# A change to a kernel

A Trainium2 kernel in raw Bass. Each change is traced through the code before it is run; then its result is given, and at the end why.

## The inputs

From the reference program:

~~~python
D_MODEL = 1024
BATCH = 1
SEQ = 1024
DEPTH = 1
MEM_LEN = 256
D_MIX = D_MODEL
SB_HEAD_DIM = 64
SB_WIDTH = D_MIX // 2
SB_HEADS = SB_WIDTH // SB_HEAD_DIM
POOL_WIDTH = D_MIX - SB_WIDTH
POOL_WINDOWS = (2, 4, 8, 16)
POOL_GROUPS = len(POOL_WINDOWS)
POOL_GROUP_DIM = POOL_WIDTH // POOL_GROUPS
IN_COLS = 3 * SB_WIDTH + POOL_WIDTH
Q_BLOCK = 128
MEM_HEADS = 4
MEM_HEAD_DIM = D_MODEL // MEM_HEADS
D_FF = 256 * ((8 * D_MODEL // 3 + 255) // 256)
FFN_RESIDUAL_WEIGHT = 0.5
EPS = 1e-6
kernel_name = "hybrid_stickbreaking_pool_macaron_layer"
_drawn_inputs = setup_inputs
def setup_inputs(seed: int = 0) -> dict:
    key = jax.random.key(seed)
    ks = jax.random.split(key, 24)
    def dense(k, shape, fan_in):
        return jax.random.normal(k, shape, jnp.float32) * fan_in ** -0.5
    def gain(k, shape):
        return 1.0 + 0.02 * jax.random.normal(k, shape, jnp.float32)
    L, D = DEPTH, D_MODEL
    return {
        "x": jax.random.normal(ks[0], (BATCH, SEQ, D), jnp.float32),
        "mem": jax.random.normal(ks[1], (BATCH, MEM_LEN, D), jnp.float32),
        "ffn1_norm": gain(ks[2], (L, D)),
        "ffn1_w_gate": dense(ks[3], (L, D, D_FF), D),
        "ffn1_w_up": dense(ks[4], (L, D, D_FF), D),
        "ffn1_w_down": dense(ks[5], (L, D_FF, D), D_FF),
        "mix_norm": gain(ks[6], (L, D)),
        "w_in": dense(ks[7], (L, D, IN_COLS), D),
        "w_pool": dense(ks[8], (L, POOL_GROUPS, POOL_GROUP_DIM, POOL_GROUP_DIM), POOL_GROUP_DIM),
        "pool_scale": gain(ks[9], (L, POOL_WIDTH)),
        "w_out": dense(ks[10], (L, D_MIX, D), D_MIX),
        "mem_q_norm": gain(ks[11], (L, D)),
        "mem_kv_norm": gain(ks[12], (L, D)),
        "mem_w_q": dense(ks[13], (L, D, D), D),
        "mem_w_kv": dense(ks[14], (L, D, 2 * D), D),
        "mem_w_o": dense(ks[15], (L, D, D), D),
        "ffn2_norm": gain(ks[16], (L, D)),
        "ffn2_w_gate": dense(ks[17], (L, D, D_FF), D),
        "ffn2_w_up": dense(ks[18], (L, D, D_FF), D),
        "ffn2_w_down": dense(ks[19], (L, D_FF, D), D_FF),
        "final_norm": gain(ks[20], (D,)),
    }
def setup_inputs(seed=0):
    import zlib
    import numpy as np
    out = dict(_drawn_inputs(seed))
    spreads = {}
    factors = {'ffn1_norm': 6.43,
     'mix_norm': 4.202,
     'pool_scale': 5.936,
     'mem_q_norm': 8.0,
     'mem_kv_norm': 8.0,
     'ffn2_norm': 22.798,
     'final_norm': 8.691}
    for name, (base, spread) in spreads.items():
        noise = np.random.default_rng([zlib.crc32(name.encode()), seed]).standard_normal(out[name].shape)
        drawn = base * np.exp(spread * noise) if base else spread * noise
        out[name] = __import__('jax').numpy.asarray(drawn.astype(out[name].dtype))
    for name, factor in factors.items():
        out[name] = (out[name] * factor).astype(out[name].dtype)
    return out
~~~

## The kernel

This version passes the check below. Parts that the changes do not touch are left out, as marked.

~~~python
from contextlib import ExitStack
import concourse.bass as bass
from concourse import mybir
ALU = mybir.AluOpType
ACT = mybir.ActivationFunctionType
F32 = mybir.dt.float32
F32R = mybir.dt.float32r
AX_X = mybir.AxisListType.X
P = 128
HALF = 512
EPS = 1e-6
POOL_WINDOWS = (2, 4, 8, 16)
PAD = max(POOL_WINDOWS)
def layer_program(nc, x, mem, ffn1_norm, ffn1_w_gate, ffn1_w_up, ffn1_w_down, mix_norm, w_in, w_pool,
                  pool_scale, w_out, mem_q_norm, mem_kv_norm, mem_w_q, mem_w_kv, mem_w_o,
                  ffn2_norm, ffn2_w_gate, ffn2_w_up, ffn2_w_down, final_norm, out):
    _, SEQ, D = x.shape
    MEM = mem.shape[1]
    F = ffn1_w_gate.shape[2]
    DC = D // P
    TC = SEQ // P
# ... lines 22 to 25 left out
    SBW = D // 2
    HEADS = SBW // 64
# ... lines 28 to 31 left out
    NG = len(POOL_WINDOWS)
# ... lines 33 to 35 left out
    assert D == 1024 and SEQ == 2 * HALF and PAIRS == 11 and MC == 2
    ctx = ExitStack()
    with ctx:
        def sb(name, shape, dt=F32, into=ctx):
            return into.enter_context(nc.sbuf_tensor(name, shape, dt))
        def sem(name):
            return ctx.enter_context(nc.semaphore(name))
        ARENA = 220
        def at(kib, name, shape, dt=F32):
            with ExitStack() as scope:
                if kib:
                    sb(f"gap_{name}", [P, kib * 256], F32, scope)
                return sb(name, shape, dt, scope)
        def laid(kib, *sets):
            made = {}
            for tensors in sets:
                place = kib
                for n, shape, dt in tensors:
                    made[n] = at(place, n, shape, dt)
# ... lines 55 to 61 left out
        xT = at(0, "xT", [P, DC, SEQ])
        raw_in = [at(32, "gate_raw", [P, 2, DC, P]), at(40, "up_raw", [P, 2, DC, P])]
        st = at(48, "st", [P, 3, HALF])
        ORDER = (1, 6, 7, 2, 5, 4, 3)
        w_hi, w_lo = {}, {}
        for n, p in enumerate(ORDER):
            w_hi[p] = at(54 + 4 * n, f"w_hi{p}", [P, QC, P], F32R)
            w_lo[p] = at(56 + 4 * n, f"w_lo{p}", [P, QC, P], F32R)
        w_hi[8] = at(102, "w_hi8", [P, QC, P], F32R)
        w_lo[8] = at(104, "w_lo8", [P, QC, P], F32R)
        made_in = []
        for n, tag in enumerate(("gate", "up")):
            made_in.append({k: at(82 + 10 * n + 2 * i, f"{tag}_{k}", [P, HALF])
                            for i, k in enumerate(("c11", "s1", "s6", "s65", "s7"))})
        xn_tmp = at(102, "xn_tmp", [P, 2, HALF])
        gain_rows = at(102, "gain_rows", [5 * DC + NG, P])
        diag = at(106, "diag", [P, HALF])
        t_hi, t_lo = {}, {}
        for k, place in (("B11", 108), ("T2", 124), ("T1", 140), ("T4", 156), ("T3", 172), ("B21", 188), ("B22", 204)):
            t_hi[k] = at(place, f"{k}_hi", [P, QC, HALF], F32R)
            t_lo[k] = at(place + 8, f"{k}_lo", [P, QC, HALF], F32R)
        RIGHT1 = {1: "B11", 2: "B21", 3: "B22", 4: "T4", 5: "T1", 6: "T2", 7: "T3"}
        b_keep = [at(172, "b_keep0", [P, DC, HALF]), at(140, "b_keep1", [P, DC, HALF])]
        b12_hi = at(156, "b12_hi", [P, QC, HALF], F32R)
        b12_lo = at(164, "b12_lo", [P, QC, HALF], F32R)
        t_tmp = [{k: at(40 + 2 * n, f"t_tmp_{k}", [P, HALF]) for n, k in enumerate(("T1", "T3", "T2", "T4"))},
                 {"T1": diag, "T3": made_in[0]["s65"], "T2": made_in[1]["s65"], "T4": made_in[1]["s6"]}]
        x_rows = at(140, "x_rows", [P, TC, D])
        sr_hi = at(32, "sr_hi", [P, 4, HALF], F32R)
        sr_lo = at(40, "sr_lo", [P, 4, HALF], F32R)
        tr_hi = at(48, "tr_hi", [P, 4, HALF], F32R)
        tr_lo = at(56, "tr_lo", [P, 4, HALF], F32R)
        sum_ring = at(64, "sum_ring", [P, 3, HALF])
        piece = {k: at(place, f"piece_{k}", [P, 6, HALF]) for k, place in (
            ("A11", 108), ("B11", 120), ("B12", 132), ("B22", 144), ("A12", 156), ("A21", 172),
            ("A22", 184), ("B21", 196))}
        t2 = at(208, "t2", [P, 6, HALF])
        y_row = at(70, "y_row", [P, 2, D])
        y_sq = at(78, "y_sq", [P, D])
# ... lines 101 to 106 stand in the diff
        neg = at(69, "neg", [P, 2 * P], F32R)[:, 0:P]
        r1 = laid(70,
                    [("wa_hi", [P, 2, DC, P], F32R), ("wa_lo", [P, 2, DC, P], F32R),
                     ("wa_raw", [P, 2, DC, P], F32)],
                    [("q_stack", [P, 2, SEQ], F32R), ("k_hi2", [P, 2, SEQ], F32R),
                     ("k_lo2", [P, 2, SEQ], F32R)],
                    [("wb_hi", [P, 2, DC, P], F32R), ("wb_lo", [P, 2, DC, P], F32R),
                     ("wb_raw", [P, 2, DC, P], F32)])
        r2 = laid(172,
                    [("v_all", [P, TC, SBW], F32)],
                    [("memT_hi", [P, DC, MEM], F32R), ("memT_lo", [P, DC, MEM], F32R),
                     ("mem_rows", [P, MC, D], F32), ("mem_tmp", [P, 2, MEM], F32),
                     ("mem_sq", [P, D], F32)],
                    [("mq_hi", [P, DC, HALF], F32R), ("mq_lo", [P, DC, HALF], F32R)])
        r3 = laid(204,
                    [("pooled", [P, NG, SEQ], F32)],
                    [("beta", [P, 4, SEQ], F32)],
                    [("mk_hi", [P, DC, MEM], F32R), ("mk_lo", [P, DC, MEM], F32R)])
        r4 = laid(32,
                    [("rest", [P, 3, SEQ], F32),
                     ("aT", [P, AT_BLOCKS, 2 * P], F32)],
                    [("mv_hi", [P, MC, D], F32R), ("mv_lo", [P, MC, D], F32R),
                     ("prob", [P, 2, HT, MEM], F32),
                     ("pT_hi", [P, MC, HALF], F32R), ("pT_lo", [P, MC, HALF], F32R)])
        with ExitStack() as scope:
            sb("gap_pool", [P, 32 * 256], F32, scope)
            for n, shape, dt in (
                    ("u", [P, PAD + SEQ], F32), ("s0", [P, PAD + SEQ], F32), ("s1", [P, PAD + SEQ], F32),
# ... lines 135 to 159 left out
        x_sq = sb("x_sq", [P, TC])
# ... lines 161 to 164 left out
        fstat = sb("fstat", [P, 8, TC])
        q_spill_hi = nc.dram_tensor("q_spill_hi", [SBW, SEQ], F32).ap()
        q_spill_lo = nc.dram_tensor("q_spill_lo", [SBW, SEQ], F32).ap()
        k_spill_hi = nc.dram_tensor("k_spill_hi", [SBW, SEQ], F32).ap()
        k_spill_lo = nc.dram_tensor("k_spill_lo", [SBW, SEQ], F32).ap()
        h_spill = nc.dram_tensor("h_spill", [2, F, HALF], F32).ap()
        ps = ctx.enter_context(nc.psum_tensor("ps", [P, 8, HALF], F32))
# ... lines 172 to 174 left out
        s_x_in = [sem(f"s_x_in{t}") for t in range(TC)]
# ... lines 176 to 296 left out
        adds_before = [sum(len(a) for a in ADDS_2[:g]) for g in range(15)]
        ADDS_ALL = adds_before[14]
        def added(r, g, j):
            return ADDS_ALL * r + adds_before[g] + max(n for n, a in enumerate(ADDS_2[g]) if a[0] == j) + 1
        def added_last(r, g, j, into):
            before = [h for h in range(g) if (j, into) in ADDS_2[h]]
            if not before:
                return ADDS_ALL * r
            return ADDS_ALL * r + adds_before[before[-1]] + ADDS_2[before[-1]].index((j, into)) + 1
        product_of = [steps2[first_of[g]][1] for g in range(14)]
        group_of = [(g // 7 + (product_of[g] in (5, 3, 2))) % 2 for g in range(14)]
        on_group = [max([h for h in range(g) if group_of[h] == group_of[g]], default=None) for g in range(14)]
        def bank2(g, j):
            return j if group_of[g] == 0 else 4 + (j + 1) % 4
        def stepped(r, e, j=3):
            return 4 * (STEPS * r + e) + j + 1
        a_in = [sem("a_in0"), sem("a_in1")]
        a_hi, a_lo = sem("a_hi"), sem("a_lo")
        a_half = sem("a_half")
        a_out, a_ehi, a_free = sem("a_out"), sem("a_ehi"), sem("a_free")
        s_wsum, s_pooled, s_pads, s_pchain, s_dchain = (
            sem("s_wsum"), sem("s_pooled"), sem("s_pads"), sem("s_pchain"), sem("s_dchain"))
        s_wp_in, s_wp_hi, s_wp = sem("s_wp_in"), sem("s_wp_hi"), sem("s_wp")
        s_pl_hi, s_pl = sem("s_pl_hi"), sem("s_pl")
        s_spill = [sem("s_spill0"), sem("s_spill1")]
        s_stack = [sem("s_stack0"), sem("s_stack1")]
        s_z, s_sig, s_scan = sem("s_z"), sem("s_sig"), sem("s_scan")
# ... lines 324 to 330 stand in the diff
        b_out, b_ehi, b_free = sem("b_out"), sem("b_ehi"), sem("b_free")
        s_mem_in, s_mem_sq, s_mem_chain, s_mem_scaled = (
            sem("s_mem_in"), sem("s_mem_sq"), sem("s_mem_chain"), sem("s_mem_scaled"))
        s_memT_ps, s_memT_tmp, s_memT_hi, s_memT = (
            sem("s_memT_ps"), sem("s_memT_tmp"), sem("s_memT_hi"), sem("s_memT"))
        s_S, s_mx, s_nmx, s_exp, s_rinv, s_prob = (
            sem("s_S"), sem("s_mx"), sem("s_nmx"), sem("s_exp"), sem("s_rinv"), sem("s_prob"))
        s_pT_ps, s_pT_hi, s_pT = sem("s_pT_ps"), sem("s_pT_hi"), sem("s_pT")
        s_fin_in, s_yT, s_ysq, s_fvar, s_fchain, s_fstd, s_y = (
            sem("s_fin_in"), sem("s_yT"), sem("s_ysq"), sem("s_fvar"), sem("s_fchain"), sem("s_fstd"), sem("s_y"))
        s_out = [sem("s_out0"), sem("s_out1")]
        XN3_FIRST = 1
        Y_BANK = (0, 2, 4, 6, 0, 2, 4, 6)
        BC_BANK = (6, 7, 6, 3, 2, 3, 2, 7)
        TOT_BANK = {2: 0, 3: 1, 4: 0, 5: 1, 6: 0, 7: 1}
        X_BY_ACT, X_BANKS = (6, 7, 4, 5), (1, 3, 4, 5)
        SQ_ORDER = {3: (5, 4, 6, 7, 0, 1, 2, 3)}
        def tok(half):
            return slice(half * HALF, (half + 1) * HALF)
        def cols(w, n):
            return w[:, n * P:(n + 1) * P].rearrange("(c p) m -> p c m", p=P)
        def wide_cols(w, n):
            rows = slice((n % 2) * D // 2, (n % 2 + 1) * D // 2)
            return w[rows, (n // 2) * 2 * P:(n // 2 + 1) * 2 * P].rearrange("(e p) m -> p e m", p=P)
        def wide(buf, slot):
            return buf[:, slot].rearrange("p c m -> p (c m)").rearrange("p (e m) -> p e m", m=2 * P)
        def plain(ap):
# ... lines 358 to 364 left out
        for half in range(2):
# ... lines 366 to 372 left out
        for n, (kind, j) in enumerate(A_TILES):
# ... lines 374 to 376 left out
            if kind == "v":
                a_work.append(("wide", n, k))
                parts = range(TC) if j % 2 else ()
# ... lines 380 to 397 left out
        for kind, _, _ in a_units:
# ... lines 399 to 401 left out
        for k, (kind, j, part) in enumerate(a_units):
            if kind == "v":
                bank = (part + 4) % TC
# ... lines 405 to 413 left out
        b_source = {"out0": w_out[0], "out1": w_out[0], "mk": mem_k, "q0": mem_w_q[0], "q1": mem_w_q[0],
                    "o0": mem_w_o[0], "o1": mem_w_o[0]}
        def tiles(kind, lo, hi):
            return [("tile", kind, j) for j in range(lo, hi)]
        def xn_steps(q, lo, hi):
            return [("xn", q, c) for c in range(lo, hi)]
        B_STEPS = tiles("out0", 0, 1) + [("mem_rms",)] + tiles("out0", 1, 3) + [("memT",)] + tiles("out0", 3, DC)
        for j in range(0, DC, 2):
            B_STEPS += tiles("mk", j, j + 1) + [("tot", 4)] * (j == 0) + tiles("mk", j + 1, j + 2)
            B_STEPS += tiles("out1", j, j + 1) + [("bc", 4)] * (j == 0)
            B_STEPS += tiles("mv", j, j + 2) + xn_steps(4, j, j + 1)
            B_STEPS += tiles("out1", j + 1, j + 2) + xn_steps(4, j + 1, j + 2)
# ... lines 426 to 429 left out
            B_STEPS += [("S", 0, h)] + tiles("q1", HD * h, HD * h + 1) + [("T", 0, h)]
            B_STEPS += tiles("q1", HD * h + 1, HD * (h + 1)) + [("PV", 0, h)]
        for h in range(MHEADS):
            B_STEPS += [("S", 1, h)] + tiles("o0", HD * h, HD * h + 1) + [("T", 1, h)]
            B_STEPS += tiles("o0", HD * h + 1, HD * (h + 1)) + [("PV", 1, h)]
        B_STEPS += tiles("o1", 0, 1) + [("tot", 6)] + tiles("o1", 1, 2) + [("bc", 6)]
        for j in range(2, DC - 2):
            B_STEPS += xn_steps(6, 2 * j - 4, 2 * j - 2) + tiles("o1", j, j + 1)
        B_STEPS += [("ffn",)] + tiles("o1", DC - 2, DC)
        B_TILES = [step for step in B_STEPS if step[0] == "tile"]
        b_tile = {step: n for n, step in enumerate(B_TILES)}
        ADDS = ("out0", "out1", "o0", "o1")
        b_first, b_hi_of, n_units, n_hi = {}, {}, 0, 0
        for step in B_STEPS:
            b_first[step] = n_units
            made = {"PV": HD, "tile": 1}.get(step[0], 0)
            if step[:2] == ("tile", "mv"):
                made = MC * (step[2] % 2)
            for k in range(n_units, n_units + made):
                b_hi_of[k] = n_hi
                n_hi += step[0] == "PV" or step[1] not in ADDS
            n_units += made
        def pv_step(w):
            return ("PV", w // MHEADS, w % MHEADS)
        M = HEADS * TC
        W = M // 2
        turns_before = [0]
        for m in range(M):
            i = 2 * PAIR_ORDER[m % TC // 2] + m % 2
            turns_before.append(turns_before[-1] + i // 4 + 1)
        def tile_at(m):
# ... lines 461 to 466 stand in the diff
            i, first = tile_at(m)[1], (z_bank[-1][1] % 4 if m else 0)
            z_bank.append((first, first + i // 4 + 1))
            z_free_after.append(max([holds.get(b, -1) + 1 for b in range(*z_bank[m])]))
            holds.update((b, m) for b in range(*z_bank[m]))
        assert all(end <= 4 for _, end in z_bank)
        def turns(m):
            i = tile_at(m)[1]
            return [(turns_before[m] + n, 4 + (turns_before[m] + n) % 3, 4 * n, min(4 * n + 4, i + 1))
                    for n in range(i // 4 + 1)]
        def aT_part(buf, m, lo_, hi_):
            first = AT_FIRST[tile_at(m)[1] // 2]
            return buf[:, first + lo_:first + hi_, (m % 2) * P:(m % 2 + 1) * P]
        STICK_LAG, TURN_LAG, VALUE_LAG = 1, 3, 6
        def next_splits(m, p):
            if m == NM - 1:
                return ()
            return (p,)
        EARLY = {5: 0, 4: 1, 3: 2}
        def adds_behind(r, e):
            g = max([g for g in range(13) if last_of[g] + (3 if g == 11 else 4) <= e], default=None)
            if g is None:
                return []
            n = e - last_of[g] - (3 if g == 11 else 4)
            at_once = 4 if g == 11 or (r == 1 and g == 12) else 2
            return [(g, *a) for a in ADDS_2[g][at_once * n:at_once * (n + 1)]]
        block = ctx.enter_context(nc.Block())
        @block.sync
        def _(sp):
# ... lines 495 to 510 left out
            def piece_load(r, name, kh, first, end):
# ... lines 512 to 514 left out
                rows = slice(f * P, (f + end - first) * P)
                src = (DOWN_W[r][rows, a * HALF:(a + 1) * HALF] if name[0] == "A" else h_spill[1 - b, rows, :])
# ... lines 517 to 575 left out
            for t in range(HT, TC):
# ... lines 577 to 579 left out
            def stack_load(h):
                if h < 2:
                    sp.wait_ge(a_out, a_done[h - 2])
                else:
                    sp.wait_ge(s_z, TC * (h - 1))
                if h in (0, HEADS - 2):
                    for slot in range(2):
                        sp.wait_ge(s_spill[slot], 32 * (2 * SBW // P - (2 if h == 0 else 0)))
                rows = slice(64 * h, 64 * (h + 1))
                for to, lower, upper in ((q_stack, q_spill_hi, q_spill_lo), (k_hi2, k_spill_hi, k_spill_hi),
                                         (k_lo2, k_spill_lo, k_spill_lo)):
                    sp.dma_start(plain(to[0:64, h % 2]), lower[rows, :]).then_inc(s_stack[h % 2], 16)
                    sp.dma_start(plain(to[64:P, h % 2]), upper[rows, :]).then_inc(s_stack[h % 2], 16)
            for n in range(len(A_TILES) + 4):
# ... lines 594 to 596 left out
                for k, (kind, j, half) in enumerate(a_units[:A_PROJ]):
                    if n >= 4 and n != 5 and kind in ("q", "k") and (
# ... lines 599 to 602 left out
                        sp.dma_start(to_hi[j * P:(j + 1) * P, tok(half)],
                                     plain(stage_hi[:, slot])).then_inc(s_spill[slot], 16)
                        sp.dma_start(to_lo[j * P:(j + 1) * P, tok(half)],
# ... lines 606 to 617 left out
            for h in range(1, HEADS):
                stack_load(h)
            sp.wait_ge(s_z, M)
            for n, (_, kind, j) in enumerate(B_TILES):
# ... lines 622 to 627 left out
                if n == 1:
                    sp.wait_ge(s_o, W)
# ... lines 630 to 639 left out
            for t in range(TC):
                sp.wait_ge(s_y, t + 1)
                sp.dma_start(out[0, t * P:(t + 1) * P, :], y_row[:, t % 2, :]).then_inc(s_out[t % 2], 16)
            for slot in range(2):
                sp.wait_ge(s_out[slot], 16 * TC // 2)
        @block.gpsimd
        def _(pool):
# ... lines 647 to 699 left out
            def sum_squares(q, c):
                nth = DC * (q - 2) + c
                total = ssq[:, tok(q % 2)]
                if c == 0:
                    return
                pool.wait_ge(s_sq, nth + 1)
# ... lines 706 to 709 left out
                else:
                    pool.wait_ge(s_ssq, nth)
                    pool.tensor_tensor(total, total, sq[:, nth % 2], ALU.add).then_inc(s_ssq, 1)
# ... lines 713 to 725 left out
            for g, w in enumerate(POOL_WINDOWS):
# ... lines 727 to 730 left out
                while step < w:
                    dst = (s0, s1)[k % 2]
                    ins = pool.tensor_tensor(dst[:, PAD:], src[:, PAD:], src[:, PAD - step:PAD + SEQ - step],
# ... lines 734 to 746 left out
        def _(pe):
# ... lines 748 to 768 left out
            def pair(ways, ready, norm, together, between={}):
                def chunk(w, d):
                    to, hi, lo, done, half = ways[w]
                    mm = three(to, hi(d), lo(d), a_hi_t[half][:, d, :], a_lo_t[half][:, d, :],
# ... lines 773 to 800 left out
            rows = GP + NG
            pe.transpose(ps[:, 0, 0:rows], gain_rows[:], ident[0:rows, 0:rows]).then_inc(s_gains_ps, 1)
            pe.wait_ge(s_xt_a, X_BY_ACT.index(BC_BANK[0]) + 1)
            norm_bc(0)
            def x_turns(lo_, hi_):
                for n in range(lo_, hi_):
# ... lines 807 to 811 left out
                    for t in range(HT, TC):
                        if n == 0:
                            pe.wait_ge(s_x_in[t], 16)
                        x_turn(t, n, bank, t == TC - 1)
# ... lines 816 to 899 left out
            def step_down(r, e):
                g, p, kh, _, k = steps2[e]
                pe.wait_ge(p2_lo, 2 * (STEPS * r + e) + 2)
                for j in range(HT):
# ... lines 904 to 916 left out
                    blk = slice(j * P, (j + 1) * P)
# ... lines 918 to 950 left out
            for step in a_work:
# ... lines 952 to 959 left out
                elif step[0] == "unit":
# ... lines 961 to 963 left out
                    for d in range(DC):
                        mm = three(ps[:, a_bank[k], :], wa_hi[:, n % 2, d, :], wa_lo[:, n % 2, d, :],
                                   a_hi_t[half][:, d, :], a_lo_t[half][:, d, :], d == 0, d == DC - 1)
                    mm.then_inc(a_out, 1)
                else:
# ... lines 969 to 971 left out
                    for t in range(TC):
                        if not second:
                            a_emptied(k + t)
                        for e in range(DC // 2):
                            d = DC // 2 * second + e
                            tt = slice(t % HT * P, (t % HT + 1) * P)
                            mm = three(ps[:, a_bank[k + t], 0:2 * P], a_hi_t[t // HT][:, d, tt],
                                       a_lo_t[t // HT][:, d, tt],
# ... lines 980 to 993 left out
            def scores(m):
                h, i = tile_at(m)
                if m % TC == 0:
                    pe.wait_ge(s_stack[h % 2], 96 * (h // 2 + 1))
                if z_free_after[m]:
                    pe.wait_ge(s_sig, 2 * z_free_after[m])
                n = (i + 1) * P
                for lo in range(0, n, HALF):
                    keys = slice(lo, min(n, lo + HALF))
                    z = ps[:, z_bank[m][0] + lo // HALF, 0:keys.stop - lo]
                    pe.matmul(z, q_stack[:, h % 2, i * P:(i + 1) * P], k_lo2[:, h % 2, keys],
                              start=True, stop=False)
                    if keys.stop == n:
                        pe.matmul(ps[:, z_bank[m][0] + lo // HALF, i * P - lo:n - lo], ident_r, neg,
                                  start=False, stop=False)
                    mm = pe.matmul(z, q_stack[:, h % 2, i * P:(i + 1) * P], k_hi2[:, h % 2, keys],
                                   start=False, stop=True)
                mm.then_inc(s_z, 1)
            def turn(m):
                pe.wait_ge(s_a, m + 1)
                for nth, bank, first, end in turns(m):
                    if nth >= 3:
                        pe.wait_ge(s_aT, nth - 2)
                    for j in range(first, end):
                        mm = pe.transpose(ps[:, bank, (j - first) * P:(j - first + 1) * P],
                                          beta[:, m % 4, j * P:(j + 1) * P], ident[:])
                    mm.then_inc(s_aT_ps, 1)
# ... lines 1021 to 1028 stand in the diff
                    lo = P if j == 2 * b + 1 else 0
                    block = AT_FIRST[b] + j
                    mm = pe.matmul(o[:, lo:], v_all[:, j, pair], aT[:, block, lo:], start=j == 0, stop=j == 2 * b + 1)
                mm.then_inc(s_o, 1)
            pe.wait_ge(a_free, z_banks_free)
            pe.wait_ge(s_neg, 2)
            pe.wait_ge(s_ident_r, 1)
            for s in range(M + VALUE_LAG):
                if s < M:
                    scores(s)
                if s < TURN_LAG:
                    for k in pool_among[s]:
                        pool_map(k)
                if s == TURN_LAG:
                    pe.wait_ge(a_free, len(a_units))
                if 0 <= s - TURN_LAG < M:
                    turn(s - TURN_LAG)
# ... lines 1046 to 1052 stand in the diff
                    _, kind, j = step
                    n = b_tile[step]
                    pe.wait_ge(b_lo, n + 1)
                    if kind == "mk" and j == 0:
                        pe.wait_ge(s_memT, DC)
                    if kind == "o0" and j == 0:
                        pe.wait_ge(b_free, b_first[pv_step(MHEADS - 1)] + HD)
                    if kind == "o1" and j == 0:
                        pe.wait_ge(b_free, b_first[pv_step(2 * MHEADS - 1)] + HD)
                    if kind == "mv":
                        for t in range(MC):
                            if j % 2 == 0:
                                pe.wait_ge(b_free, k + t - 3)
                            for e in range(DC // 2):
                                d = DC // 2 * (j % 2) + e
                                tt = slice(t * P, (t + 1) * P)
                                mm = three(ps[:, 4 + (k + t) % 4, 0:2 * P], memT_hi[:, d, tt], memT_lo[:, d, tt],
                                           wide(wb_hi, n % 2)[:, e], wide(wb_lo, n % 2)[:, e],
                                           d == 0, d == DC - 1)
                            if j % 2:
                                mm.then_inc(b_out, 1)
                        if j % 2 == 0:
                            mm.then_inc(b_half, 1)
                        continue
                    if k >= 4:
                        pe.wait_ge(b_free, k - 3)
                    bank = ps[:, 4 + k % 4, :]
# ... lines 1080 to 1087 stand in the diff
                            continue
                        half = int(kind[-1])
                        if kind in ("q0", "q1") and j == 0:
                            pe.wait_ge(s_xn, DC * NTH[4 + half] + d + 1)
                        mm = three(bank, wb_hi[:, n % 2, d, :], wb_lo[:, n % 2, d, :],
                                   a_hi_t[half][:, d, :], a_lo_t[half][:, d, :], *ends)
                    mm.then_inc(b_out, 1)
                elif step[0] == "memT":
                    pe.wait_ge(s_mem_scaled, MC)
                    for c in range(DC):
                        if c >= 4:
                            pe.wait_ge(s_memT_tmp, c - 3)
                        for t in range(MC):
                            mm = pe.transpose(ps[:, c % 4, t * P:(t + 1) * P],
                                              mem_rows[:, t, c * P:(c + 1) * P], ident[:])
                        mm.then_inc(s_memT_ps, 1)
                elif step[0] == "tot":
                    if step[1] == 4:
                        pe.wait_ge(s_memT_tmp, DC)
                    norm_tot(step[1])
                elif step[0] == "bc":
                    norm_bc(step[1])
                elif step[0] == "S":
                    _, half, h = step
                    w = half * MHEADS + h
                    pe.wait_ge(b_free, b_first[("tile", f"q{half}", HD * (h + 1) - 1)] + 1)
                    if w >= 1:
                        pe.wait_ge(s_exp, HT * w)
                    for t in range(HT):
                        tt = slice(t * P, (t + 1) * P)
# ... lines 1118 to 1134 left out
                elif step[0] == "PV":
# ... lines 1136 to 1138 left out
                    for e in range(HD):
                        pe.wait_ge(b_free, k - 3)
                        ch = slice((HD * h + e) * P, (HD * h + e + 1) * P)
# ... lines 1142 to 1147 left out
            for t in range(HT, TC):
                y_turn(t)
        @block.scalar
        def _(act):
            def copy(to, src, scale=1.0):
                return act.activation(to, src, ACT.Copy, scale=scale)
            def square(q, c):
                nth = DC * (q - 2) + c
                if nth >= 2:
                    act.wait_ge(s_ssq, nth - 1)
                chunk = SQ_ORDER[q][c] if q in SQ_ORDER else c
                act.activation(sq[:, nth % 2], xT[:, chunk, tok(q % 2)], ACT.Square).then_inc(s_sq, 1)
# ... lines 1160 to 1162 left out
            def xn_hi(q, c):
                act.wait_ge(s_xn_tmp, DC * NTH[q] + c + 1)
                if q in (0, 6):
                    copy(t_hi["B11" if c < QC else "B21"][:, c % QC, :], b_keep[0][:, c, :]).then_inc(s_xn_hi, 1)
                else:
                    copy(a_hi_t[q % 2][:, c, :], xn_tmp[:, c % 2]).then_inc(s_xn_hi, 1)
            def weight_hi(r, m, p):
# ... lines 1170 to 1177 left out
                copy(wide_block(w_hi[p][:]), src).then_inc(p1_whi, 1)
            def first_hi(r, which):
                act.wait_ge(p1_in[which], 32 * (PAIRS * r + 1))
                for i in range(2):
                    for j in range(2):
                        copy(wide_block(w_hi[C_SLOT[which, i, j]][:]),
                             wide_block(raw_in[which][:, i, QC * j:QC * (j + 1), :])).then_inc(c_whi, 1)
            def second_hi(r, n):
                act.wait_ge(t_b, 8 * r + n + 1)
                to = b12_hi if n < QC else t_hi["B22"]
                copy(to[:, n % QC, :], b_keep[1][:, n, :]).then_inc(t_bhi, 1)
            def right_hi(r, c, k):
# ... lines 1190 to 1192 left out
                copy(t_hi[k][:, c, :], t_tmp[c % 2][k][:]).then_inc(t_thi, 1)
# ... lines 1194 to 1215 left out
            def copy_out(r, m, p, k):
# ... lines 1217 to 1229 left out
                copy(made_in[m % 2][k][:], ps[:, bank1(m, p), :]).then_inc(p1_copy, 1)
# ... lines 1231 to 1247 left out
            def split_hi(r, e):
# ... lines 1249 to 1254 left out
                copy(sr_hi[:, e % 4, :], src).then_inc(p2_hi, 1)
                src, ready = side_b(r, e)
                act.wait_ge(*ready)
                copy(tr_hi[:, e % 4, :], src).then_inc(p2_hi, 1)
# ... lines 1259 to 1299 left out
            for c in X_BY_ACT:
                act.wait_ge(s_xt_ps, c + 1)
                copy(xT[:, c, tok(0)], ps[:, c, :]).then_inc(s_xt_a, 1)
            act.wait_ge(s_gains_ps, 1)
            copy(gains[:], ps[:, 0, 0:GP + NG]).then_inc(s_gains, 1)
            first_hi(0, 0)
            def x_copy(n):
                act.wait_ge(s_xt_ps, DC + n + 1)
                copy(xT[:, n, tok(1)], ps[:, X_BANKS[n % 4], :]).then_inc(s_xt_a, 1)
# ... lines 1309 to 1317 left out
            def a_weight(n):
# ... lines 1319 to 1324 left out
                copy(wa_hi[:, n % 2], wa_raw[:, n % 2]).then_inc(a_hi, 1)
# ... lines 1326 to 1354 left out
            copy(ident_r, ident[:]).then_inc(s_ident_r, 1)
            def pool_hi_part(k):
# ... lines 1357 to 1360 left out
                copy(pool_hi[:, half], pooled[:, g, tok(half)]).then_inc(s_pl_hi, 1)
            spills = [0, 0]
            def empty(step):
                if step == ("split", 4):
                    act.wait_ge(s_wp_in, 16)
                    copy(wp_hi[:], wp_raw[:]).then_inc(s_wp_hi, 1)
# ... lines 1367 to 1378 left out
                if kind == "pool":
                    copy(a_hi_t[part][:, DC // 2 + j, :], bank,
# ... lines 1381 to 1383 left out
                elif kind in ("q", "k"):
# ... lines 1385 to 1387 left out
                    copy(stage_hi[:, slot], bank).then_inc(a_ehi, 1)
# ... lines 1389 to 1396 left out
            def b_weight(n):
# ... lines 1398 to 1404 left out
                copy(wb_hi[:, n % 2], wb_raw[:, n % 2]).then_inc(b_hi, 1)
            for s in range(M + VALUE_LAG):
                if s < M:
                    n = (tile_at(s)[1] + 1) * P
                    act.wait_ge(s_z, s + 1)
                    z = ps[:, slice(*z_bank[s]), :].rearrange("p b n -> p (b n)")[:, 0:n]
                    if s >= 3:
                        act.wait_ge(s_a, s - 2)
                    act.activation(rest[:, s % 3, 0:n], z, ACT.Sigmoid, scale=-SB_SCALE).then_inc(s_sig, 1)
                    if s < NG:
                        act.wait_ge(s_pl, 2 * (s + 1))
                    if s >= 4:
                        act.wait_ge(s_aT_ps, turns_before[s - 3])
                    act.activation(beta[:, s % 4, 0:n], z, ACT.Sigmoid, scale=SB_SCALE).then_inc(s_sig, 1)
                if s < TURN_LAG:
                    for k in pool_among[s]:
                        empty(("unit", k))
                m = s - TURN_LAG
                if m == 0:
                    for slot in range(2):
                        act.wait_ge(s_spill[slot], 32 * (2 * SBW // P))
                if 0 <= m < M:
                    for nth, bank, first, end in turns(m):
                        act.wait_ge(s_aT_ps, nth + 1)
                        if m % 2 == 0 and first == 0 and m >= 4:
                            act.wait_ge(s_o, m // 2 - 1)
                        copy(aT_part(aT, m, first, end),
                             ps[:, bank, 0:(end - first) * P].rearrange("p (j t) -> p j t", t=P)
                             ).then_inc(s_aT, 1)
                if s >= VALUE_LAG and (s - VALUE_LAG) % 2 == 0:
                    w = (s - VALUE_LAG) // 2
# ... lines 1436 to 1443 stand in the diff
            for step in B_STEPS:
                k = b_first[step]
                if step[0] == "tile":
                    _, kind, j = step
                    if kind == "mk":
                        act.wait_ge(b_out, k + 1)
                        copy(mk_hi[:, j, :], ps[:, 4 + k % 4, 0:MEM]).then_inc(b_ehi, 1)
                    elif kind == "mv" and j % 2:
                        for t in range(MC):
                            act.wait_ge(b_out, k + t + 1)
                            copy(mv_hi[:, t, (j - 1) * P:(j + 1) * P],
                                 ps[:, 4 + (k + t) % 4, 0:2 * P]).then_inc(b_ehi, 1)
                    elif kind in ("q0", "q1"):
                        act.wait_ge(b_out, k + 1)
                        copy(mq_hi[:, j, :], ps[:, 4 + k % 4, :]).then_inc(b_ehi, 1)
                    if b_tile[step] + 2 < len(B_TILES):
                        b_weight(b_tile[step] + 2)
                    if kind in ADDS:
                        act.wait_ge(b_free, k + 1)
                        square((4 if kind[:-1] == "out" else 6) + int(kind[-1]), j)
                elif step[0] == "mem_rms":
                    act.wait_ge(s_mem_in, 16 * MC)
                    for c in range(MC):
                        if c:
                            act.wait_ge(s_mem_sq, c)
                        act.activation(mem_sq[:], mem_rows[:, c, :], ACT.Square,
                                       accum_out=mvar[:, 0, c:c + 1]).then_inc(s_mem_sq, 1)
                    act.wait_ge(s_mem_chain, 1)
                    act.activation(mvar[:, 2, :], mvar[:, 1, :], ACT.Sqrt).then_inc(s_mem_sq, 1)
                elif step[0] == "memT":
                    for c in range(DC):
                        act.wait_ge(s_memT_tmp, c + 1)
                        copy(memT_hi[:, c, :], mem_tmp[:, c % 2]).then_inc(s_memT_hi, 1)
# ... lines 1477 to 1489 left out
                elif step[0] == "T":
# ... lines 1491 to 1495 left out
                    copy(pT_hi[:].rearrange("p m t -> p (m t)"),
                         ps[:, 2:4, :].rearrange("p m t -> p (m t)")).then_inc(s_pT_hi, 1)
                elif step[0] == "PV":
                    _, half, h = step
                    for e in range(HD):
                        act.wait_ge(b_out, k + e + 1)
                        copy(a_hi_t[half][:, HD * h + e, :], ps[:, 4 + (k + e) % 4, :]).then_inc(b_ehi, 1)
# ... lines 1503 to 1527 left out
            for t in range(HT, TC):
                if t + 1 < TC:
# ... lines 1530 to 1532 left out
        def _(dve):
            def lo(to, value, hi):
                return dve.tensor_tensor(to, value, plain(hi), ALU.subtract)
# ... lines 1536 to 1564 left out
            def xn_lo(q, c):
                dve.wait_ge(s_xn_hi, DC * NTH[q] + c + 1)
                if q in (0, 6):
                    k = "B11" if c < QC else "B21"
                    lo(t_lo[k][:, c % QC, :], b_keep[0][:, c, :], t_hi[k][:, c % QC, :]).then_inc(s_xn, 1)
                else:
                    lo(a_lo_t[q % 2][:, c, :], xn_tmp[:, c % 2], a_hi_t[q % 2][:, c, :]).then_inc(s_xn, 1)
            def xn(q, c):
# ... lines 1573 to 1582 left out
                dve.scalar_tensor_tensor(out=b_keep[0][:, c, :] if q in (0, 6) else xn_tmp[:, c % 2],
                                         in0=xT[:, c, tok(q % 2)],
# ... lines 1585 to 1590 left out
            def weight_lo(r, m, p):
                src = wide_block(raw_block(m, p)) if p in (1, 2, 4) else st_at(m, p)
                dve.wait_ge(p1_whi, nth_product(r, m, p))
                lo(wide_block(w_lo[p][:]), src, wide_block(w_hi[p][:])).then_inc(p1_wlo, 1)
            def first_lo(r, which):
                for i in range(2):
                    for j in range(2):
                        slot = C_SLOT[which, i, j]
                        dve.wait_ge(c_whi, 8 * r + 4 * which + 2 * i + j + 1)
                        lo(wide_block(w_lo[slot][:]), wide_block(raw_in[which][:, i, QC * j:QC * (j + 1), :]),
                           wide_block(w_hi[slot][:])).then_inc(c_wlo, 1)
            def second_lo(r, n):
                to_hi, to_lo = (b12_hi, b12_lo) if n < QC else (t_hi["B22"], t_lo["B22"])
                dve.wait_ge(t_bhi, 8 * r + n + 1)
                lo(to_lo[:, n % QC, :], b_keep[1][:, n, :], to_hi[:, n % QC, :]).then_inc(t_blo, 1)
            def second(r):
# ... lines 1607 to 1610 left out
                for n in range(DC):
                    if r == 0:
                        dve.wait_ge(s_xt_a, HT + n + 1)
                    dve.scalar_tensor_tensor(out=b_keep[1][:, n, :], in0=xT[:, n, tok(1)],
# ... lines 1615 to 1636 left out
            def right_lo(r, c, k):
                dve.wait_ge(t_thi, nth_t(r, k, c))
                lo(t_lo[k][:, c, :], t_tmp[c % 2][k][:], t_hi[k][:, c, :]).then_inc(t_tlo, 1)
# ... lines 1640 to 1689 left out
            def split_lo(r, e):
                src, _ = side_a(r, e)
                dve.wait_ge(p2_hi, 2 * (STEPS * r + e) + 1)
                lo(sr_lo[:, e % 4, :], src, sr_hi[:, e % 4, :]).then_inc(p2_lo, 1)
                src, _ = side_b(r, e)
                dve.wait_ge(p2_hi, 2 * (STEPS * r + e) + 2)
                lo(tr_lo[:, e % 4, :], src, tr_hi[:, e % 4, :]).then_inc(p2_lo, 1)
# ... lines 1697 to 1738 left out
            def add(r, g, j, into):
                half_d, half = into
                to = xT[:, HT * half_d + j, tok(half)]
# ... lines 1742 to 1787 left out
            def x_copy(c):
                dve.wait_ge(s_xt_ps, c + 1)
                dve.tensor_copy(xT[:, c, tok(0)], ps[:, c, :]).then_inc(s_xt, 1)
# ... lines 1791 to 1804 left out
            def a_weight(n):
                dve.wait_ge(a_hi, n + 1)
                lo(wa_lo[:, n % 2], wa_raw[:, n % 2], wa_hi[:, n % 2]).then_inc(a_lo, 1)
# ... lines 1808 to 1828 left out
            def pool_lo_part(k):
                g, half = divmod(k, 2)
                dve.wait_ge(s_pl_hi, k + 1)
                lo(pool_lo[:, half], pooled[:, g, tok(half)], pool_hi[:, half]).then_inc(s_pl, 1)
            spills = [0, 0]
            def empty(step):
                if step == ("split", 4):
                    dve.wait_ge(s_wp_hi, 1)
                    lo(wp_lo[:], wp_raw[:], wp_hi[:]).then_inc(s_wp, 1)
                if step[0] == "split":
                    a_weight(step[1])
                elif step[0] == "unit":
# ... lines 1841 to 1858 left out
                    if kind == "pool":
                        to = a_lo_t[part][:, DC // 2 + j, :]
                        dve.scalar_tensor_tensor(out=to, in0=bank, scalar=gains[:, GP + j:GP + j + 1],
                                                 in1=plain(a_hi_t[part][:, DC // 2 + j, :]), op0=ALU.mult,
# ... lines 1863 to 1865 left out
                    elif kind in ("q", "k"):
# ... lines 1867 to 1869 left out
                        lo(stage_lo[:, slot], bank, stage_hi[:, slot]).then_inc(a_free, 1)
# ... lines 1871 to 1888 left out
                        empty(step)
            dve.wait_ge(s_counts, PAD)
            dve.wait_ge(s_pads, 3)
            for step in a_empty[2:]:
                empty(step)
            def b_weight(n):
                dve.wait_ge(b_hi, n + 1)
                lo(wb_lo[:, n % 2], wb_raw[:, n % 2], wb_hi[:, n % 2]).then_inc(b_lo, 1)
            def stick(m):
                n = (tile_at(m)[1] + 1) * P
                r = rest[:, m % 3, 0:n]
                dve.wait_ge(s_sig, 2 * m + 1)
                dve.tensor_tensor_scan(r[:, ::-1], r[:, ::-1], r[:, ::-1], 1.0, ALU.mult,
                                       ALU.bypass).then_inc(s_scan, 1)
                dve.wait_ge(s_scan, m + 1)
                dve.wait_ge(s_sig, 2 * (m + 1))
                dve.tensor_tensor(beta[:, m % 4, 0:n - 1], beta[:, m % 4, 0:n - 1],
                                  rest[:, m % 3, 1:n], ALU.mult).then_inc(s_a, 1)
            for s in range(M + VALUE_LAG):
                if 0 <= s - STICK_LAG < M:
                    stick(s - STICK_LAG)
                if s < TURN_LAG:
                    for k in pool_among[s]:
                        empty(("unit", k))
                m = s - TURN_LAG
                if m == 0:
                    for slot in range(2):
# ... lines 1916 to 1926 stand in the diff
            for step in B_STEPS:
                k = b_first[step]
                if step[0] == "tile":
                    _, kind, j = step
                    if kind in ADDS:
                        half = int(kind[-1])
                        dve.wait_ge(b_out, k + 1)
                        dve.tensor_tensor(xT[:, j, tok(half)], ps[:, 4 + k % 4, :], xT[:, j, tok(half)],
                                          ALU.add).then_inc(b_free, 1)
                    elif kind == "mk":
                        dve.wait_ge(b_ehi, b_hi_of[k] + 1)
                        lo(mk_lo[:, j, :], ps[:, 4 + k % 4, 0:MEM], mk_hi[:, j, :]).then_inc(b_free, 1)
                    elif kind == "mv" and j % 2:
                        for t in range(MC):
                            c256 = slice((j - 1) * P, (j + 1) * P)
                            dve.wait_ge(b_ehi, b_hi_of[k + t] + 1)
                            lo(mv_lo[:, t, c256], ps[:, 4 + (k + t) % 4, 0:2 * P],
                               mv_hi[:, t, c256]).then_inc(b_free, 1)
                    elif kind in ("q0", "q1"):
                        dve.wait_ge(b_ehi, b_hi_of[k] + 1)
                        lo(mq_lo[:, j, :], ps[:, 4 + k % 4, :], mq_hi[:, j, :]).then_inc(b_free, 1)
                    if b_tile[step] + 2 < len(B_TILES):
                        b_weight(b_tile[step] + 2)
                elif step[0] == "mem_rms":
                    dve.wait_ge(s_mem_sq, MC)
                    dve.tensor_scalar(mvar[:, 1, :], mvar[:, 0, :], 1.0 / D, EPS, ALU.mult,
                                      ALU.add).then_inc(s_mem_chain, 1)
                    dve.wait_ge(s_mem_sq, MC + 1)
# ... lines 1955 to 1958 left out
                elif step[0] == "memT":
                    for c in range(DC + 1):
# ... lines 1961 to 1967 left out
                        if c:
                            dve.wait_ge(s_memT_hi, c)
                            lo(memT_lo[:, c - 1, :], mem_tmp[:, (c - 1) % 2],
# ... lines 1971 to 1993 left out
                elif step[0] == "T":
# ... lines 1995 to 1997 left out
                    lo(pT_lo[:].rearrange("p m t -> p (m t)"), ps[:, 2:4, :].rearrange("p m t -> p (m t)"),
                       pT_hi[:].rearrange("p m t -> p (m t)")).then_inc(s_pT, 1)
                elif step[0] == "PV":
                    _, half, h = step
                    for e in range(HD):
                        dve.wait_ge(b_ehi, b_hi_of[k + e] + 1)
                        lo(a_lo_t[half][:, HD * h + e, :], ps[:, 4 + (k + e) % 4, :],
                           a_hi_t[half][:, HD * h + e, :]).then_inc(b_free, 1)
# ... lines 2006 to 2025 left out
            for t in range(HT, TC):
                if t + 1 < TC:
# ... lines 2028 to 2047 left out
~~~

## The check

Each version is built for the chip and then run in the instruction-level simulator with its race detector on. The run must end, and the outputs must be finite and agree with the reference within bounds. A version can fail by a data race, a semaphore race, a deadlock, NaN or inf, wrong values, a read of memory that it has not written, or a refusal by the build. The simulator fills memory that was never written with NaN and refuses most reads of bytes that still belong to an earlier tile.

## Change 1, to the kernel above

~~~diff
--- before.py
+++ after.py
@@ -101,6 +101,7 @@
         gain_all = at(82, "gain_all", [P, D])
         sq = at(94, "sq", [P, 2, HALF])
         ssq = at(98, "ssq", [P, SEQ])
+        o_raw = at(94, "o_raw", [P, 2, SEQ])
         a_hi_t = [at(108, "act_hi0", [P, DC, HALF], F32R), at(140, "act_hi1", [P, DC, HALF], F32R)]
         a_lo_t = [at(124, "act_lo0", [P, DC, HALF], F32R), at(156, "act_lo1", [P, DC, HALF], F32R)]
         ident_r = at(68, "ident_r", [P, 2 * P], F32R)[:, 0:P]
@@ -324,7 +325,7 @@
         s_neg, s_ident_r = sem("s_neg"), sem("s_ident_r")
         s_a = sem("s_a")
         s_aT_ps, s_aT = sem("s_aT_ps"), sem("s_aT")
-        s_o, s_o_hi, s_o_free = sem("s_o"), sem("s_o_hi"), sem("s_o_free")
+        s_o, s_o_free, s_act_hi, s_act = sem("s_o"), sem("s_o_free"), sem("s_act_hi"), sem("s_act")
         b_in = [sem("b_in0"), sem("b_in1")]
         b_hi, b_lo = sem("b_hi"), sem("b_lo")
         b_half = sem("b_half")
@@ -461,6 +462,9 @@
             return m // TC, 2 * PAIR_ORDER[m % TC // 2] + m % 2
         def pair_at(w):
             return w // (TC // 2), PAIR_ORDER[w % (TC // 2)]
+        def whole_at(w):
+            h, nth = w // (TC // 2), w % (TC // 2)
+            return [(h // 2, {2: 0, 3: 1}[nth])] if h % 2 and nth >= 2 else []
         z_bank, z_free_after = [], []
         holds = {}
         for m in range(M):
@@ -1021,8 +1025,8 @@
             def values(w):
                 h, b = pair_at(w)
                 pe.wait_ge(s_aT, turns_before[2 * w + 2])
-                if w:
-                    pe.wait_ge(s_o_free, w)
+                if w >= 2:
+                    pe.wait_ge(s_o_free, w - 1)
                 pair = slice((h // 2) * P, (h // 2 + 1) * P)
                 o = ps[:, 7, (w % 2) * 2 * P:(w % 2 + 1) * 2 * P]
                 for j in range(2 * b + 2):
@@ -1046,7 +1050,8 @@
                 if s >= VALUE_LAG and (s - VALUE_LAG) % 2 == 0:
                     values((s - VALUE_LAG) // 2)
             pe.wait_ge(s_aT, turns_before[M])
-            pe.wait_ge(s_o_free, W - 2)
+            pe.wait_ge(s_o_free, W)
+            pe.wait_ge(s_act, HEADS - 2)
             for step in B_STEPS:
                 k = b_first[step]
                 if step[0] == "tile":
@@ -1080,8 +1085,8 @@
                     order = [*range(DC // 2, DC), *range(DC // 2)] if kind == "out0" else range(DC)
                     for d in order:
                         ends = d == order[0], d == order[-1]
-                        if n == 0 and d == DC // 2 - 1:
-                            pe.wait_ge(s_o_free, W)
+                        if kind in ("out0", "out1") and j == 0 and d == DC // 2 - 1:
+                            pe.wait_ge(s_act, HEADS - 1 + int(kind[-1]))
                         if kind == "mk":
                             mm = three(bank[:, 0:MEM], wb_hi[:, n % 2, d, :], wb_lo[:, n % 2, d, :],
                                        memT_hi[:, d, :], memT_lo[:, d, :], *ends)
@@ -1436,8 +1441,13 @@
                     h, b = pair_at(w)
                     rows = slice(64 * (h % 2), 64 * (h % 2 + 1))
                     act.wait_ge(s_o, w + 1)
-                    copy(a_hi_t[b // 2][rows, h // 2, b % 2 * 2 * P:(b % 2 + 1) * 2 * P],
-                         ps[rows, 7, (w % 2) * 2 * P:(w % 2 + 1) * 2 * P]).then_inc(s_o_hi, 1)
+                    if h >= 4:
+                        act.wait_ge(s_act, 2 * (h // 2 - 1))
+                    copy(o_raw[rows, h // 2 % 2, b * 2 * P:(b + 1) * 2 * P],
+                         ps[rows, 7, (w % 2) * 2 * P:(w % 2 + 1) * 2 * P]).then_inc(s_o_free, 1)
+                    for c, half in whole_at(w):
+                        act.wait_ge(s_o_free, w + 1)
+                        copy(a_hi_t[half][:, c, :], o_raw[:, c % 2, tok(half)]).then_inc(s_act_hi, 1)
                 if s == M + 2:
                     b_weight(0)
                     b_weight(1)
@@ -1916,11 +1926,10 @@
                         dve.wait_ge(s_spill[slot], 32 * (2 * SBW // P))
                 if s >= VALUE_LAG and (s - VALUE_LAG) % 2 == 0:
                     w = (s - VALUE_LAG) // 2
-                    h, b = pair_at(w)
-                    at = (slice(64 * (h % 2), 64 * (h % 2 + 1)), h // 2, slice(b % 2 * 2 * P, (b % 2 + 1) * 2 * P))
-                    dve.wait_ge(s_o_hi, w + 1)
-                    lo(a_lo_t[b // 2][at], ps[at[0], 7, (w % 2) * 2 * P:(w % 2 + 1) * 2 * P],
-                       a_hi_t[b // 2][at]).then_inc(s_o_free, 1)
+                    for c, half in whole_at(w):
+                        dve.wait_ge(s_act_hi, 2 * c + half + 1)
+                        lo(a_lo_t[half][:, c, :], o_raw[:, c % 2, tok(half)], a_hi_t[half][:, c, :]
+                           ).then_inc(s_act, 1)
                 if s == M + 2:
                     b_weight(0)
                     b_weight(1)
~~~

### Trace

1. The diff, in order.
   - `o_raw = at(94, ..., [P, 2, SEQ])`: new SBUF name at KiB 94.
   - Semaphores: `s_o_hi` goes; `s_act_hi` and `s_act` arrive.
   - `whole_at(w)`: lists a finished (chunk, half).
   - `values(w)`: the wait becomes `s_o_free >= w - 1`, and only from w = 2. Touches PSUM bank 7.
   - PE before `B_STEPS`: `s_o_free` W (was W-2), plus `s_act` HEADS-2.
   - PE in out0/out1, j == 0: waits on `s_act`.
   - ACT: copies bank 7 into `o_raw`, then `o_raw` into `a_hi_t`.
   - DVE: subtracts from `o_raw` instead of from bank 7.

2. Space at 94. `o_raw` takes 2*1024*4 = 8 KiB, 94 to 102. Slot 0 lies on `sq` (94-98) and slot 1 on `ssq` (98-102). The r1 sets are 24 KiB each (for wa, three tensors of 8 KiB); with `place = kib` at the head of each set they run 70 to 94, so they stop where `o_raw` begins. The second half of `made_in` also covers 92-102, but it belongs to the FFN products. No growth of the arena.

3. Can the B phase overwrite `o_raw` too early through `sq`? ACT's `square(4, 0)` waits `b_free >= 1`, which follows DVE's add, which follows `b_out` of tile out0 0. PE enters `B_STEPS` only after `s_act >= 6`, so chunks 0, 1 and 2 have been read by DVE. Chunk 2 is the last user of slot 0, so `sq` is safe.

4. And `ssq`, over slot 1 with chunk 3? Pool's `sum_squares(4, 0)` returns at once; the c = 1 call waits for the second square, which follows tile out0 1, itself behind out0 0. That tile's last chunk, d = 3, waits `s_act >= 7`, which is chunk 3 half 0. Pool writes `tok(0)` there, the same half. For q = 5 the wait is 8 in out1. Both halves close.

5. Counts. `whole_at` returns an entry for odd h at nth 2 and 3: 2 per head pair, 8 in all = HEADS. DVE's n-th release comes in order (0,0), (0,1), (1,0), so `s_act_hi >= 2*c + half + 1` matches. ACT for h = 4 waits `s_act >= 2`, chunk 0 released before slot 0 is reused; h = 6 waits 4. Those DVE subtractions stand at earlier s values in DVE's stream and need only earlier ACT work, so no cycle appears. ACT's read of its own `o_raw` writes is behind `s_o_free >= w + 1`, which counts its own copies.

6. Is half 0 full at nth 2? That needs pairs b = 0 and b = 1 among the first three of `PAIR_ORDER`, whose line is left out. The table is written against that order, and nothing printed contradicts it. Left open.

7. New operands: ACT reads 64 rows of PSUM at partition 0 or 64 and writes fp32 SBUF at the same rows; the second copy writes F32R as other ACT copies do. DVE's inputs `o_raw` and `a_hi_t` both start at partition 0, so no quadrant mismatch arises.

8. Now bank 7. `o = ps[:, 7, (w % 2) * 2 * P : ...]`: w even uses columns 0-255, w odd 256-511, both in the same 2 KiB bank. Before, `pe.wait_ge(s_o_free, w)` held the matmuls of w until pair w-1 had left the bank. Now `s_o_free >= w - 1` covers only pair w-2. The bytes are disjoint, but may PE write one half while ACT reads the other? The Trainium skill's PSUM page says a TensorE write and a ScalarE read in one bank and quadrant at one time raise `PSUM_COLLISION`, disjoint columns included. PE writes all 128 partitions and ACT reads 64 of them, so quadrants are shared.

9. Does another wait order ACT's copy of w-1 before `values(w)`? PE runs `values(w)` at s = 2w+6; ACT copies pair w-1 at s = 2w+4, after that step's sigmoid and after its turn copies for m = 2w+1.
   - `s_aT >= turns_before[2w+2]`: satisfied by the turns of m = 2w+1, which stand just before the copy. It does not cover the copy.
   - `scores(2w+6)`: waits on sigmoids of the bank's earlier holder. Adjacent tiles get adjacent, disjoint banks, so the holder is at most m = 2w+4, whose sigmoids precede the copy in ACT's stream.
   - `turn(2w+3)`: `s_a` needs the sigmoids of 2w+3 only. `s_aT >= nth - 2` at its last turn is turns_before[2w+4] - 3. With pair w+1 at b = 2 or 3 that pair makes four turns, so the value is turns_before[2w+2] + 1, and a turn copy behind ACT's copy of w-1 is required. With b = 0 or 1 it makes two turns; the value is turns_before[2w+2] - 1 and nothing is required.

10. So some middle pairs are ordered by the turns and others are not. The tail is clearest. M = 64, W = 32. `values(30)` runs at s = 66, `values(31)` at s = 68. At s = 67 and 68 PE has neither scores (s >= M) nor turns (m = 64, 65). Before `values(31)` PE has only `s_aT >= turns_before[64]` and `s_o_free >= 30`. ACT does the turns of m = 63 at s = 66 ahead of its copy of pair 30, and `s_o_free` 30 is the copy of pair 29, earlier still.

11. In time: `values(30)` ends and raises `s_o` to 31. ACT, waiting on that value, starts reading bank 7 columns 0-255. PE goes directly to `values(31)` and writes columns 256-511. Both waits of PE are already met or due before ACT's copy of 30, and nothing links the two. The first such pair is at w = 1, where the guard `if w >= 2` drops the wait entirely; whether turns order it depends on pair 2's b.

12. The accumulation bits themselves do not suffer: each pair's group ends before the next `start=True` in the same queue, and TensorE completes in order. The values in the other half stay. The defect is the simultaneous access alone.

13. Weighing: the `o_raw` aliasing and the counts hold; the pair order is unseen. The relaxed wait lets PE write bank 7 while ACT reads it, at the tail with no ordering wait at all. The forecast is a race report for a PSUM bank conflict; if only byte overlap counted, the version would likely pass.

Verdict before the run: it fails with a data race (chance of passing: 27 in 100).

### Result

The version failed with a data race.

~~~text
PsumBankConflict: PSUM bank conflict (core 0): PE WRITE(ps) and the earlier Activation READ(ps) both use PSUM bank 7, partitions 0-31, and nothing orders them: the earlier instruction is Activation instruction #593 and engine PE is only synchronized with Activation instructions through #592.
Prior Instruction I-14329 : ACT Activation wait:S[s_o]>=1 out=[dt.float32@o_raw_set:[[2048, 64], [1, 256]]] in=[dt.float32@ps_set+3584:[[4096, 64], [1, 256]], 0, 1, 0] func=ActivationFunctionType.Copy  update:S[s_o_free]++1
Current Instruction I-6392 :  PE Matmult wait:S[s_aT]>=6 out=[dt.float32@ps_set+3840:[[4096, 128], [1, 256]]] in=[dt.float32@aT_set:[[3072, 128], [1, 256]], dt.float32@v_all_set:[[4096, 128], [1, 128]]] start_tensor_calc=True stop_tensor_calc=False tile_size=(128, 128) tile_position=(0, 0) 
~~~

## Trying a fix

Steps 8 and 11 found it. The message shows the pair at w = 1, with PE's `s_aT` >= 6 and no `s_o_free` wait. It writes bank 7 while Activation #593, which waited `s_o` >= 1, reads pair 0; PE is synchronized only through #592. Both pairs share bank 7, so `values(w)` needs `s_o_free` >= w.

~~~diff
--- before.py
+++ after.py
@@ -1026,6 +1026,6 @@
                 h, b = pair_at(w)
                 pe.wait_ge(s_aT, turns_before[2 * w + 2])
-                if w >= 2:
-                    pe.wait_ge(s_o_free, w - 1)
+                if w:
+                    pe.wait_ge(s_o_free, w)
                 pair = slice((h // 2) * P, (h // 2 + 1) * P)
                 o = ps[:, 7, (w % 2) * 2 * P:(w % 2 + 1) * 2 * P]
~~~

Each bank 7 copy raises `s_o_free` once, so count w means pair w-1 has left before PE writes again. That copy needs only `s_o` >= w and earlier DVE releases, so no cycle appears; PE already waits for W before `B_STEPS`. The staging in `o_raw` stays. The remaining risk is the left-out `PAIR_ORDER` or an unseen user of KiB 94 to 102, which this early report could have hidden; the printed counts make a pass likely. Chance of passing: 90 in 100.

The patched version passed the check.

The run confirms in simulation, not on a chip, that waiting for pair w-1 cures the conflict. It gives up the overlap of PE filling one half of bank 7 while ACT reads the other; the `o_raw` staging stays. The forecast's "needs only `s_o` >= w and earlier DVE releases" fits the copy's own waits; in ACT's stream it also stands behind sigmoids and turn copies. No printed place repeats the slip.

## Why change 1 failed

The rule, from the Trainium skill's PSUM page, is that a TensorE write and a ScalarE read that run at the same time conflict by bank and quadrant, even in disjoint columns.

Before the change, `if w:` / `pe.wait_ge(s_o_free, w)` kept them apart: DVE raised `s_o_free` after its own bank 7 read, which itself waited for ACT's copy through `s_o_hi`.

A chip is exposed too: the page says that the colliding reads mostly return wrong data.

The trace in hindsight. The forecast was right. Steps 8 to 11 decided it, and step 11 named w = 1 as the first candidate.

Step 11 left open whether turns order w = 1. The message settles that: six turns for the first two pairs mean one pair with 2 and one with 4. The report fits a 2-turn third pair, whose last turn waits for 8 - 3 = 5; a 4-turn third pair would wait for 10 - 3 = 7, which lies behind the copy of pair 0.

Step 6 left `PAIR_ORDER` open; the passing run of the patched version bears out the `whole_at` table in simulation. The unordered tail pair of step 10 was not reported, and the restored wait covers it as well.

To carry over. When a wait is relaxed to let a producer fill one half of a PSUM bank while another engine reads the other half, compare banks and quadrants, not columns, and check that some remaining wait covers the last read of that bank.
